# A change to a kernel

A Trainium2 kernel in raw Bass. Each change is traced through the code before it is run; then its result is given, and at the end why.

## The inputs

From the reference program:

~~~python
D_MODEL = 1024
BATCH = 1
SEQ = 256
DEPTH = 2
GRID_W = 64
CTX_LEN = 256
N_MOD = 9
NA_HEADS = 8
HEAD_DIM = 64
NA_WIDTH = NA_HEADS * HEAD_DIM
NA_KH = 8
NA_KW = 16
POOL_GROUPS = 4
POOL_CH = 128
POOL_WIDTH = POOL_GROUPS * POOL_CH
POOL_WINDOWS = (2, 4, 8, 16)
MIX_WIDTH = NA_WIDTH + POOL_WIDTH
IN_WIDTH = 3 * NA_WIDTH + POOL_WIDTH
D_FF = 2816
ROPE_THETA = 10000.0
ROPE_PAIRS = HEAD_DIM // 4
RMS_EPS = 1e-6
NEG_INF = -1e30
DEPTH_2 = 4
CHUNK = 64
N_MIXERS = 3
N_GLA = (DEPTH_2 + 2) // 3
N_MLA = (DEPTH_2 + 1) // 3
N_CONV = DEPTH_2 // 3
ALPHA = (2 * DEPTH_2) ** 0.25
BETA = (8 * DEPTH_2) ** -0.25
LN_EPS = 1e-5
PLE_DIM = 256
D_FF_2 = 4 * D_MODEL
MAX_OFFSET = 4096
GLA_HEADS = 4
GLA_DK = D_MODEL // 2 // GLA_HEADS
GLA_DV = D_MODEL // GLA_HEADS
GLA_GATE_RANK = 16
GLA_TAU = 16.0
GLA_HK = GLA_HEADS * GLA_DK
GLA_HV = GLA_HEADS * GLA_DV
GLA_SPLITS = [GLA_HK, 2 * GLA_HK, 2 * GLA_HK + GLA_HV, 2 * GLA_HK + GLA_HV + D_MODEL]
MLA_HEADS = 8
MLA_NOPE = 128
def setup_inputs(seed=0):
    out = dict(first_inputs(seed))
    for name, value in second_inputs(seed + 1).items():
        if name != "x":
            out[name + "_2"] = value
    return out
def setup_inputs(seed=0):
    import zlib
    import numpy as np
    out = dict(_drawn_inputs(seed))
    spreads = {}
    factors = {'b_mod': 3.867,
     'na_rpb': 8.0,
     'pool_scale': 3.437,
     'gla_b_gate_2': 7.887,
     'gla_norm_g_2': 8.0,
     'mla_q_norm_2': 8.0,
     'mla_kv_norm_2': 8.0}
    for name, (base, spread) in spreads.items():
        noise = np.random.default_rng([zlib.crc32(name.encode()), seed]).standard_normal(out[name].shape)
        drawn = base * np.exp(spread * noise) if base else spread * noise
        out[name] = __import__('jax').numpy.asarray(drawn.astype(out[name].dtype))
    for name, factor in factors.items():
        out[name] = (out[name] * factor).astype(out[name].dtype)
    return out
~~~

## The kernel

This version passes the check below. Parts that the changes do not touch are left out, as marked.

~~~python
from contextlib import ExitStack
import numpy as np
import concourse.bass as bass
from concourse import mybir
F32 = mybir.dt.float32
F32R = mybir.dt.float32r
I32 = mybir.dt.int32
ALU = mybir.AluOpType
ACT = mybir.ActivationFunctionType
AX = mybir.AxisListType
P = 128
D = 1024
DK = D // P
T = 256
TT = 2 * T
DEPTH = 2
# ... lines 17 to 22 left out
NA_HEADS, HEAD_DIM, NA_KH, NA_KW = 8, 64, 8, 16
NA_WIDTH = NA_HEADS * HEAD_DIM
POOL_WINDOWS = (2, 4, 8, 16)
ROPE_PAIRS = HEAD_DIM // 4
NEG = -1e30
ALPHA = (2 * DEPTH_2) ** 0.25
CHUNK = 64
GLA_HEADS, GLA_DK, GLA_DV, GLA_RANK, GLA_TAU = 4, 128, 256, 16, 16.0
MLA_HEADS, MLA_NOPE, MLA_ROPE, MLA_V = 8, 128, 64, 128
# ... lines 32 to 34 left out
RAW, CUT = 4, 2
SC = 256
MOD_SLOTS = N_MOD * D // SC
class Signal:
    def __init__(self, sem):
        self.sem, self.n = sem, 0
class Counts:
    def __init__(self, a, d, h=0, l=0, v=0, slot=0):
        self.a, self.d, self.h, self.l, self.v, self.slot = a, d, h, l, v, slot
# ... lines 44 to 49 stand in the diff
    "slot_used",
    "act_evicted",
    "dve_evicted",
    "hidden_hi",
    "hidden_lo",
    "mod_rows",
    "mod_turned",
# ... lines 57 to 65 left out
        self.lo_ready = Signal(sems["lo_ready"])
        self.hi_ready = Signal(sems["hi_ready"])
        self.slot_used = Signal(sems["slot_used"])
        self.act_evicted = Signal(sems["act_evicted"])
        self.dve_evicted = Signal(sems["dve_evicted"])
        self.hidden_hi = Signal(sems["hidden_hi"])
        self.hidden_lo = Signal(sems["hidden_lo"])
        self.mod_rows = Signal(sems["mod_rows"])
        self.mod_turned = Signal(sems["mod_turned"])
        self.mod_done = Signal(sems["mod_done"])
# ... lines 76 to 80 left out
def constants():
# ... lines 82 to 86 left out
    for p in range(P):
# ... lines 88 to 91 left out
        first = (d % (2 * ROPE_PAIRS)) < ROPE_PAIRS
# ... lines 93 to 112 left out
    first = np.ones((P, GLA_HEADS * T), np.float32)
# ... lines 114 to 118 left out
    half = MLA_ROPE // 2
# ... lines 120 to 130 left out
COL = {}
# ... lines 132 to 134 left out
def build(nc, A, out, upto=99):
    with ExitStack() as ctx:
# ... lines 137 to 142 left out
        xt = sb("xt", [P, DK, TT])
        a_hi = sb("a_hi", [P, DK, TT], F32R)
        a_lo = sb("a_lo", [P, DK, TT], F32R)
        w_raw = sb("w_raw", [P, RAW, DK, SC])
        w_hi = sb("w_hi", [P, CUT, DK, SC], F32R)
        w_lo = sb("w_lo", [P, CUT, DK, SC], F32R)
        tmp_g = sb("tmp_g", [P, 2, TT])
        tmp_y = sb("tmp_y", [P, 2, TT])
        r_tmp = sb("r_tmp", [P, TT])
# ... lines 152 to 155 left out
        ones = sb("ones", [P, P])
        fac = sb("fac", [P, DK, 2])
# ... lines 158 to 161 left out
        bank = [ctx.enter_context(nc.psum_tensor(f"bank{i}", [P, 512], F32)) for i in range(8)]
# ... lines 163 to 183 left out
            bias = sb("bias", [P, 2, NA_HEADS, T], F32, h)
# ... lines 185 to 242 left out
        rpb_pad = nc.dram_tensor("rpb_pad", [DEPTH, NA_HEADS * (2 * NA_KH - 1), 127], F32)
        total = []
        def walk(who, e):
            S = Signals(sems)
            pe, act, dve, pool, sp = (who == x for x in ("pe", "act", "dve", "pool", "sp"))
            at = Place()
            h_hi_f = h_hi[:].rearrange("p a t -> p (a t)")
            h_lo_f = h_lo[:].rearrange("p a t -> p (a t)")
            z_f = z[:].rearrange("p a t -> p (a t)")
            xt_f = xt[:].rearrange("p a t -> p (a t)")
            def val(n, i, step):
                return n if i is None else i * step + n
            def part(flat, col, i, step, n):
                return flat[:, col:col + n] if i is None else flat[:, bass.ds(i * step + col, n)]
            def border():
                if pe or act or dve or pool:
                    for s in (S.act, S.dve, S.pe, S.pool, S.act_evicted, S.dve_evicted, S.hidden_hi, S.hidden_lo, S.mod_rows, S.mod_done):
                        if s.n and not (pe and s is S.pe):
# ... lines 261 to 272 stand in the diff
                dst = w_raw[:, n % RAW, 0:kt, 0:width] if view is None else view(w_raw[:, n % RAW, :, :])
                s = src()
                if n >= RAW:
                    count = val(2 * (n - RAW + 1), i, 2 * step)
                    if i is not None:
                        count = e.snap(count)
                    e.wait_ge(S.lo_ready.sem, count)
                e.dma_start(dst, s).then_inc(landed[n % RAW], 16)
            def cut(m, i=None, step=0):
                if total and m >= total[0]:
                    return
                for half in range(2):
                    c = slice(half * P, half * P + P)
                    raw, hi, lo = w_raw[:, m % RAW, :, c], w_hi[:, m % CUT, :, c], w_lo[:, m % CUT, :, c]
                    if act:
                        if half == 0:
                            e.wait_ge(landed[m % RAW], val(16 * (m // RAW + 1), i, 16 * step // RAW))
                        if m >= CUT:
                            e.wait_ge(S.slot_used.sem, val(2 * (m - CUT) + half + 1, i, 2 * step))
                        e.activation(hi, raw, ACT.Copy).then_inc(S.hi_ready.sem, 1)
                    if dve:
                        e.wait_ge(S.hi_ready.sem, val(2 * m + half + 1, i, 2 * step))
                        e.tensor_tensor(lo, raw, hi.bitcast(F32), ALU.subtract).then_inc(S.lo_ready.sem, 1)
            def ahead(n, i, step):
                cut(n + CUT, i, step)
            def three(dst, hi, lo, rhs_hi, rhs_lo, start, stop):
# ... lines 299 to 305 stand in the diff
                    for k in range(kt):
                        r_hi, r_lo = rhs(k0 + k)
                        mm = three(dst, w_hi[:, n % CUT, k, m * P:m * P + P], w_lo[:, n % CUT, k, m * P:m * P + P],
                                   r_hi, r_lo, first and k == 0, last and k == kt - 1)
                    mm.then_inc(S.slot_used.sem, halves)
            def matrix(w):
                return w.rearrange("(k p) m -> p k m", p=P)
            def mod_rows(n, i, step, j, per):
                layer, ms = at.mod_layer, at.mod_slot + j
                w = matrix(A["w_mod"][layer])
                b, count = bank[4 + j % 2][0:4, 0:SC], S.mod_rows.n + j
                load(n, i, step, lambda: w[:, :, ms * SC:ms * SC + SC] if i is None
                     else w[:, :, bass.ds(e.snap(i * (per * SC) + ms * SC), SC)])
                if pe:
                    if count > 1:
                        e.wait_ge(S.mod_rows.sem, val(count - 1, i, per))
                    e.wait_ge(S.lo_ready.sem, val(2 * n + 2, i, 2 * step))
                    for k in range(DK):
                        e.matmul(b, c_cut[:, k, :], w_hi[:, n % CUT, k, :], start=k == 0, stop=False)
                        mm = e.matmul(b, c_cut[:, k, :], w_lo[:, n % CUT, k, :], start=False, stop=k == DK - 1)
                    mm.then_inc(S.slot_used.sem, 2)
                ahead(n, i, step)
                if dve:
                    e.wait_ge(S.slot_used.sem, val(2 * n + 2, i, 2 * step))
                    if count > 1:
                        e.wait_ge(S.mod_turned.sem, val(count - 1, i, per))
                    e.tensor_copy(rows_mod[:, j % 2, :], b).then_inc(S.mod_rows.sem, 1)
            def mod_turn(i, j, per):
                t = (at.mod_layer * MOD_SLOTS + at.mod_slot + j) * 2
                b, count = bank[6 + j % 2], S.mod_rows.n + j
                if pe:
                    e.wait_ge(S.mod_rows.sem, val(count + 1, i, per))
                    if count > 1:
                        e.wait_ge(S.mod_done.sem, val(2 * count - 2, i, 2 * per))
                    for m in range(2):
                        mm = e.matmul(b[:, 2 * m:2 * m + 2], rows_mod[:, j % 2, m * P:m * P + P], mod_sum[:, :], start=True, stop=True)
                    mm.then_inc(S.mod_turned.sem, 1)
                if act:
                    e.wait_ge(S.mod_turned.sem, val(count + 1, i, per))
                    for m in range(2):
                        e.activation(part(mod[:], 2 * (t + m), i, 4 * per, 2), b[:, 2 * m:2 * m + 2], ACT.Identity,
                                     bias=part(cols[:], COL["b_mod"] + t + m, i, 2 * per, 1)).then_inc(S.mod_done.sem, 1)
            def mods_done(count):
                S.mod_rows.n += count
                S.mod_turned.n += count
                S.mod_done.n += 2 * count
                at.mod_slot += count
# ... lines 353 to 359 stand in the diff
                            mod_turn(i, j - 1, per)
                    mod_turn(i, per - 1, per)
                rep(passes, body)
                at.slot += passes * per
                mods_done(passes * per)
# ... lines 365 to 371 stand in the diff
                if dve and mod_per:
                    e.wait_ge(S.dve.sem, S.dve.n)
                if pe:
# ... lines 375 to 382 stand in the diff
                            if mod_per:
                                mod_rows(n, i, step, p * mod_per + g, per * mod_per)
                                n += 1
                            col = first_col + p * SC
                            load(n, i, step, lambda: wm[:, k0:k0 + kt, col:col + SC] if i is None
                                 else wm[:, k0:k0 + kt, bass.ds(e.snap(i * (per * SC) + col), SC)], kt)
# ... lines 389 to 395 stand in the diff
                            n += 1
                        evict(i, p, per, lambda m: val(2 * n - 1 + m, i, 2 * step), b)
# ... lines 398 to 404 stand in the diff
                    mods_done(mod_per * pairs)
            def hidden_at(flat, p, m, i, per, n):
                return part(flat, (2 * p + m) * n, i, 2 * per * n, n)
            def cut_hidden(i, p, per, n, base):
                for m in range(2):
                    if act:
                        e.wait_ge(S.dve_evicted.sem, val(base[0] + 2 * p + m + 1, i, 2 * per))
                        e.activation(hidden_at(h_hi_f, p, m, i, per, n), tmp_y[:, m, 0:n], ACT.Copy).then_inc(S.hidden_hi.sem, 1)
                for m in range(2):
                    if dve:
                        e.wait_ge(S.hidden_hi.sem, val(base[1] + 2 * p + m + 1, i, 2 * per))
                        e.tensor_tensor(hidden_at(h_lo_f, p, m, i, per, n), tmp_y[:, m, 0:n],
                                        hidden_at(h_hi_f, p, m, i, per, n).bitcast(F32), ALU.subtract).then_inc(S.hidden_lo.sem, 1)
            def gate_up(w, t0, pairs, n, mod_per):
# ... lines 419 to 424 stand in the diff
                if pe:
                    e.wait_ge(S.act_evicted.sem, S.act_evicted.n)
                    e.wait_ge(S.dve_evicted.sem, S.dve_evicted.n)
# ... lines 428 to 438 stand in the diff
                                 else wm[:, :, bass.ds(e.snap(i * (per * SC) + col), SC)])
                            if pe:
# ... lines 441 to 450 stand in the diff
                                    e.wait_ge(S.dve_evicted.sem, val(base.d + 2 * p - 1 + m, i, 2 * per))
                                    e.activation(tmp_g[:, m, 0:n], bank[m][:, 0:n], ACT.Silu).then_inc(S.act_evicted.sem, 1)
                        if dve:
                            for m in range(2):
                                e.wait_ge(S.slot_used.sem, val(2 * s + m + 1, i, 2 * step))
                                e.wait_ge(S.act_evicted.sem, val(base.a + 2 * p + m + 1, i, 2 * per))
                                e.wait_ge(S.hidden_hi.sem, val(base.h + 2 * p - 1 + m, i, 2 * per))
                                e.wait_ge(S.hidden_lo.sem, val(base.l + 2 * p - 1 + m, i, 2 * per))
# ... lines 459 to 465 stand in the diff
                for s in (S.act_evicted, S.dve_evicted, S.hidden_hi, S.hidden_lo):
                    s.n += 2 * pairs
                if mod_per:
                    mods_done(mod_per * pairs)
            def to_z(n, add=False):
                def evict(i, p, per, used, b):
                    for m in range(2):
                        dst = part(z_f, (2 * p + m) * TT, i, 2 * per * TT, n)
                        if act and not add:
                            e.wait_ge(S.slot_used.sem, used(m))
                            e.activation(dst, b[m][:, 0:n], ACT.Copy).then_inc(S.act_evicted.sem, 1)
                        if dve and add:
                            e.wait_ge(S.slot_used.sem, used(m))
                            e.tensor_tensor(dst, dst, b[m][:, 0:n], ALU.add).then_inc(S.dve_evicted.sem, 1)
                return evict
            def residual_to_z(i, p, per, used, b):
# ... lines 482 to 488 left out
            def copy_to(flat, width, n, scale=1.0, func=ACT.Copy):
                def evict(i, p, per, used, b):
# ... lines 491 to 496 left out
            def a_op(n):
                return lambda k: (a_hi[:, k, 0:n], a_lo[:, k, 0:n])
            def token_major(w, first_col, slots, n, dst):
# ... lines 500 to 504 left out
                for s in range(slots):
                    nn = at.slot
                    load(nn, None, 0, lambda: wm[:, :, first_col + s * SC:first_col + (s + 1) * SC])
                    if pe:
# ... lines 509 to 511 left out
                        for t in range(tb):
                            for k in range(DK):
                                x_hi, x_lo = (x[:, k, t * P:t * P + P] for x in (a_hi, a_lo))
                                v_hi, v_lo = (x[:, nn % CUT, k, :] for x in (w_hi, w_lo))
                                mm = three(bank[t][:, 0:SC], x_hi, x_lo, v_hi, v_lo, k == 0, k == DK - 1)
                        mm.then_inc(S.slot_used.sem, 2)
                    ahead(nn, None, 0)
                    if dve:
                        e.wait_ge(S.slot_used.sem, 2 * nn + 2)
                        for t in range(tb):
# ... lines 522 to 541 stand in the diff
                    e.activation(r_tmp[:, 0:n], bank[6][:, 0:n], ACT.Sqrt, bias=stat[:, eps:eps + 1], scale=scale).then_inc(S.act.sem, 1)
                S.act.n += 1
                if dve:
                    e.wait_ge(S.act.sem, S.act.n)
                    e.reciprocal(r_tmp[:, 0:n], r_tmp[:, 0:n]).then_inc(S.dve.sem, 1)
                S.dve.n += 1
            def vec(name, row, n=1):
                return cols[:, COL[name] + row:COL[name] + row + n]
            def streams(n):
                return [(s, slice(s * T, s * T + T)) for s in range(n // T)]
            def factor(layer, g_row, chunk, add, times):
                if dve:
                    g = vec("norm_g", (layer * 6 + g_row) * DK, DK).unsqueeze(2).to_broadcast([P, DK, 2])
                    e.scalar_tensor_tensor(out=fac[:, :, :], in0=mod_vec(layer, chunk), scalar=add if add else times,
# ... lines 556 to 603 stand in the diff
                w_gu, w_d = A["w_ffn_gate_up"][layer, f], A["w_ffn_down"][layer, f]
                for j, (t0, tiles) in enumerate(parts):
                    gate_up(w_gu, t0, tiles // 2, n, (mod_a, mod_b)[j])
                    if pe:
                        e.wait_ge(S.hidden_lo.sem, S.hidden_lo.n)
                    if dve:
# ... lines 610 to 617 stand in the diff
                first = {"act": S.act.n, "dve": S.dve.n, "pe": S.pe.n}
                order = {"act": [], "dve": [], "pe": []}
                for t in range(U + 2):
                    if t < U:
                        order["pe"].append(("scores", t))
                        order["act"] += [("copy", t)] * (units[t]["biased"] < units[t]["keys"])
                        order["dve"] += [("bias", t)] * (units[t]["biased"] > 0) + [("max", t)]
# ... lines 625 to 641 left out
                for kind, u in order.get(who, []):
# ... lines 643 to 647 left out
                    if kind == "scores":
# ... lines 649 to 651 left out
                        for j, (lhs, rhs) in enumerate(x["scores"]):
                            mm = e.matmul(s_bank[:, 0:n], lhs, rhs, start=j == 0, stop=j == len(x["scores"]) - 1)
# ... lines 654 to 662 left out
                        e.tensor_tensor(pr[:, 0:b], s_bank[:, 0:b], x["bias"], ALU.add).then_inc(S.dve.sem, 1)
# ... lines 664 to 861 left out
            def mix(layer, last):
# ... lines 863 to 871 left out
                for qt in range(2):
                    for half in range(2):
                        qrow = 2 * qt + half
                        for kr in range(ROWS):
                            src = bass.AP(tensor=rpb_pad, offset=(layer * rpb_rows + NA_KH - 1 + kr - qrow) * 127,
# ... lines 877 to 882 left out
                gemm(w, [(0, DK)], 2, 2, a_op(n), copy_to(ut[:].rearrange("p a t -> p (a t)"), TT, n), S.act_evicted,
                     first_col=3 * NA_WIDTH)
# ... lines 885 to 887 left out
                base_p, base_d = S.pe.n, S.dve.n
# ... lines 889 to 916 left out
                if not last:
                    units = []
                    for h in range(NA_HEADS):
                        rows = slice((h % 2) * HEAD_DIM, (h % 2 + 1) * HEAD_DIM)
                        for q in range(2):
                            units.append(dict(head=h, q=q, keys=T, biased=0, bias=None,
                                              scores=[(qk[rows, h // 2, T + q * P:T + q * P + P], qk[rows, 4 + h // 2, T:TT])]))
                    e_border()
                    attention(units, lambda x, kb: (v_na[:, 2 + kb, x["head"] * HEAD_DIM:(x["head"] + 1) * HEAD_DIM], (x["head"] % 2) * HEAD_DIM),
# ... lines 926 to 932 stand in the diff
                    border()
            def pe_wait_all():
                if pe:
# ... lines 936 to 989 stand in the diff
                    if act:
                        for m in range(2):
                            e.wait_ge(S.slot_used.sem, used(m))
                            e.wait_ge(S.dve_evicted.sem, val(base.d + 2 * p - 1 + m, i, 2 * per))
                            e.activation(tmp_g[:, m, 0:T], b[m][:, 0:T], ACT.Relu).then_inc(S.act_evicted.sem, 1)
                    if dve:
                        for m in range(2):
                            e.wait_ge(S.act_evicted.sem, val(base.a + 2 * p + m + 1, i, 2 * per))
                            e.wait_ge(S.hidden_hi.sem, val(base.h + 2 * p - 1 + m, i, 2 * per))
                            e.wait_ge(S.hidden_lo.sem, val(base.l + 2 * p - 1 + m, i, 2 * per))
                            e.tensor_tensor(tmp_y[:, m, 0:T], tmp_g[:, m, 0:T], tmp_g[:, m, 0:T], ALU.mult).then_inc(S.dve_evicted.sem, 1)
                    cut_hidden(i, p, per, T, (base.d, base.h))
                gemm(A["mlp_w1_2"][i], [(0, DK)], 16, 4, a_op(T), squared_relu, S.act_evicted)
                for s in (S.dve_evicted, S.hidden_hi, S.hidden_lo):
# ... lines 1004 to 1011 stand in the diff
                load(n, None, 0, lambda: src, view=view)
                if pe:
                    e.wait_ge(S.lo_ready.sem, 2 * n + 2)
                    hi, lo = view(w_hi[:, n % CUT, :, :]), view(w_lo[:, n % CUT, :, :])
                    for dst, ops in tiles:
                        for k in range(kt):
                            mm = three(dst, *ops(hi, lo, k), k == 0, k == kt - 1)
                    mm.then_inc(S.slot_used.sem, 2)
# ... lines 1020 to 1026 left out
            def ple(i):
                base_p = S.pe.n
                for k in range(2):
                    if pe:
                        side_wait()
                        for b in range(2):
                            mm = e.transpose(bank[4 + k][:, b * P:b * P + P], p_in[:, b, k * P:k * P + P], eye[:, :])
# ... lines 1034 to 1057 left out
                base = Counts(a=S.act_evicted.n, d=S.dve_evicted.n, v=S.dve.n)
                def gated(i, p, per, used, b):
                    for m in range(2):
                        if act:
                            e.wait_ge(S.slot_used.sem, used(m))
                            e.wait_ge(S.dve_evicted.sem, base.d + 2 * p - 1 + m)
                            e.activation(tmp_g[:, m, 0:T], b[m][:, 0:T], ACT.Sigmoid).then_inc(S.act_evicted.sem, 1)
                        if dve:
                            t = 2 * p + m
                            e.wait_ge(S.act_evicted.sem, base.a + t + 1)
                            e.tensor_tensor(tmp_y[:, m, 0:T], tmp_g[:, m, 0:T], pj[:, t, :], ALU.mult).then_inc(S.dve_evicted.sem, 1)
                            e.wait_ge(S.dve_evicted.sem, base.d + t + 1)
                            e.tensor_tensor(xt[:, t, 0:T], xt[:, t, 0:T], tmp_y[:, m, 0:T], ALU.add).then_inc(S.dve.sem, 1)
                gemm(A["ple_w_gate_2"][i], [(0, DK)], 4, 4, a_op(T), gated, S.act_evicted)
                S.dve_evicted.n += 8
# ... lines 1073 to 1079 stand in the diff
                    if act:
                        e.wait_ge(S.dve.sem, base_d + k + 1)
                        e.activation(a_hi[:, k, 0:T], src(k), ACT.Copy).then_inc(S.act.sem, 1)
                    if dve:
                        e.wait_ge(S.act.sem, base_a + k + 1)
                        e.tensor_tensor(a_lo[:, k, 0:T], src(k), a_hi[:, k, 0:T].bitcast(F32), ALU.subtract).then_inc(S.dve.sem, 1)
# ... lines 1086 to 1094 left out
            def gla(j):
# ... lines 1096 to 1107 left out
                if pe:
                    side_wait()
                    for k in range(DK):
                        mm = e.matmul(bank[6][0:GLA_RANK, 0:T], w_glr[:, k, :], xt[:, k, 0:T], start=k == 0, stop=k == DK - 1)
# ... lines 1112 to 1117 left out
                for h in range(GLA_HEADS):
                    if pe:
                        e.wait_ge(S.dve.sem, S.dve.n)
                        mm = e.matmul(bank[4 + h % 2][:, (h // 2) * T:(h // 2) * T + T], w_gate[:, h * P:h * P + P], g_rank[:, :],
# ... lines 1122 to 1125 left out
                if act:
                    e.wait_ge(S.pe.sem, S.pe.n)
                    for h in range(GLA_HEADS):
                        e.activation(e_l[:, h, :], bank[4 + h % 2][:, (h // 2) * T:(h // 2) * T + T], ACT.Identity,
                                     bias=vec("gla_b_gate_2", j * GLA_HEADS + h)).then_inc(S.act.sem, 1)
# ... lines 1131 to 1493 left out
    arrays, A = {}, {}
# ... lines 1495 to 1497 left out
        A[name] = nc.dram_tensor(f"in_{name}", a.shape, mybir.dt.from_np(a.dtype), kind="ExternalInput").ap()
# ... lines 1499 to 1502 left out
~~~

## The check

Each version is built for the chip and then run in the instruction-level simulator with its race detector on. The run must end, and the outputs must be finite and agree with the reference within bounds. A version can fail by a data race, a semaphore race, a deadlock, NaN or inf, wrong values, a read of memory that it has not written, or a refusal by the build. The simulator fills memory that was never written with NaN and refuses most reads of bytes that still belong to an earlier tile. The race detector takes semaphore waits and drains, with what follows from them, as order. Queue order serves between TensorE's matmuls and transposes, except in the row-tile case below; on another engine it does not order a compute instruction's write after an earlier compute instruction's read, whatever the distance. It also counts as data races, when nothing orders them, two engines on one PSUM bank and 32-partition quadrant, reads included; two matmuls from different row tiles of one tiling mode into one bank and quadrant; and two Pool instructions in which different Q7 cores both read or both write the same 16 partitions, the cores being counted from each operand's start partition. A wait on an engine's compute instruction covers its earlier compute instructions. Most reads of SBUF or PSUM bytes last written under another tensor's name are refused, padding included.

## Change 1, to the kernel above

~~~diff
--- before.py
+++ after.py
@@ -44,6 +44,8 @@
 class Place:
     def __init__(self):
         self.slot, self.side, self.mod_layer, self.mod_slot = 0, 0, 0, 0
+        self.a_ready = None
+        self.x_ready = None
 SIGNALS = (
     "lo_ready",
     "hi_ready",
@@ -261,12 +263,17 @@
                             e.wait_ge(s.sem, s.n)
                     if at.slot and not pe:
                         e.wait_ge(S.slot_used.sem, 2 * at.slot)
-            def rep(times, body):
+            def rep(times, body, peel=False):
+                if times == 1 or peel:
+                    body(None, 0)
+                    times, start = times - 1, 1
+                else:
+                    start = 0
                 if times == 1:
-                    body(None)
-                elif pe or act or dve or sp:
+                    body(None, start)
+                elif times and (pe or act or dve or sp):
                     with e.Fori(0, times) as i:
-                        body(i)
+                        body(i, start)
             def load(n, i, step, src, kt=DK, width=SC, view=None):
                 if not sp:
                     return
@@ -299,7 +306,19 @@
                 e.matmul(dst, hi, rhs_hi, start=start, stop=False)
                 e.matmul(dst, hi, rhs_lo, start=False, stop=False)
                 return e.matmul(dst, lo, rhs_hi, start=False, stop=stop)
-            def slot_products(n, i, step, kt, k0, rhs, dsts, first=True, last=True):
+            def slot_products(n, i, step, kt, k0, rhs, dsts, first=True, last=True, ready=None):
+                if ready:
+                    for k in range(kt):
+                        e.wait_ge(S.dve.sem, ready[k])
+                        r_hi, r_lo = rhs(k0 + k)
+                        for m, dst in enumerate(dsts):
+                            if k == 0:
+                                e.wait_ge(S.lo_ready.sem, 2 * n + m + 1)
+                            mm = three(dst, w_hi[:, n % CUT, k, m * P:m * P + P], w_lo[:, n % CUT, k, m * P:m * P + P],
+                                       r_hi, r_lo, first and k == 0, last and k == kt - 1)
+                            if k == kt - 1:
+                                mm.then_inc(S.slot_used.sem, 1)
+                    return
                 halves = 2 // len(dsts)
                 for m, dst in enumerate(dsts):
                     e.wait_ge(S.lo_ready.sem, val(2 * n + m + halves, i, 2 * step))
@@ -353,7 +372,7 @@
                 if at.mod_slot == MOD_SLOTS:
                     at.mod_layer, at.mod_slot = at.mod_layer + 1, 0
             def mods(passes, per):
-                def body(i):
+                def body(i, first):
                     for j in range(per):
                         mod_rows(at.slot + j, i, per, j, per)
                         if j:
@@ -365,7 +384,8 @@
             def mod_vec(layer, chunk):
                 o = (layer * N_MOD + chunk) * DK * 2
                 return mod[:, o:o + 2 * DK].rearrange("p (k s) -> p k s", s=2)
-            def gemm(w, kgs, pairs, per, rhs, evict, by, mod_per=0, first_col=0):
+            def gemm(w, kgs, pairs, per, rhs, evict, by, mod_per=0, first_col=0, sums=None):
+                ready, at.a_ready = at.a_ready, None
                 each = len(kgs) + mod_per
                 step = per * each
                 base = by.n
@@ -375,8 +395,8 @@
                     e.wait_ge(S.act_evicted.sem, S.act_evicted.n)
                     e.wait_ge(S.dve_evicted.sem, S.dve_evicted.n)
                 wm = matrix(w) if sp else None
-                def body(i):
-                    for p in range(per):
+                def body(i, start):
+                    for p in range(start * per, (start + 1) * per):
                         n = at.slot + p * each
                         b = bank[2 * (p % 2):2 * (p % 2) + 2]
                         for g, (k0, kt) in enumerate(kgs):
@@ -389,7 +409,10 @@
                             if pe:
                                 if g == 0 and (p >= 2 or i is not None):
                                     e.wait_ge(by.sem, val(base + 2 * (p - 1), i, 2 * per))
-                                slot_products(n, i, step, kt, k0, rhs, b_ap(b), g == 0, g == len(kgs) - 1)
+                                slot_products(n, i, step, kt, k0, rhs, b_ap(b), g == 0, g == len(kgs) - 1,
+                                              ready if p == 0 and g == 0 and i is None else None)
+                            if sums and g == 0 and p:
+                                sums(p - 1)
                             ahead(n, i, step)
                             if mod_per:
                                 mod_turn(i, p * mod_per + g, per * mod_per)
@@ -398,7 +421,9 @@
                 width = rhs(0)[0].shape[-1]
                 def b_ap(b):
                     return [x[:, 0:width] for x in b]
-                rep(pairs // per, body)
+                rep(pairs // per, body, peel=ready is not None)
+                if sums:
+                    sums(pairs - 1)
                 at.slot += pairs * each
                 by.n += 2 * pairs
                 if mod_per:
@@ -419,6 +444,7 @@
                 per = 1 if mod_per else 2
                 each = 2 + mod_per
                 step = per * each
+                ready, at.a_ready = at.a_ready, None
                 wm = matrix(w) if sp else None
                 if dve and mod_per:
                     e.wait_ge(S.dve.sem, S.dve.n)
@@ -428,11 +454,12 @@
                 base = Counts(a=S.act_evicted.n, d=S.dve_evicted.n, h=S.hidden_hi.n, l=S.hidden_lo.n, slot=at.slot)
                 def body(i, p0, per):
                     for p in range(p0, p0 + per):
+                        first = ready if p == 0 and i is None else None
                         s = base.slot + p * each - 1
                         for half in range(2):
                             s += 1
                             if mod_per:
-                                mod_rows(s, i, step, half, 2)
+                                mod_rows(s, i, step, 2 * p + half, 2 * per)
                                 s += 1
                             col = half * D_FF + t0 * P + p * SC
                             load(s, i, step, lambda: wm[:, :, col:col + SC] if i is None
@@ -441,10 +468,11 @@
                                 by, b0 = (S.dve_evicted, base.d) if half else (S.act_evicted, base.a)
                                 e.wait_ge(by.sem, val(b0 + 2 * p, i, 2 * per))
                                 slot_products(s, i, step, DK, 0, lambda k: (a_hi[:, k, 0:n], a_lo[:, k, 0:n]),
-                                              [bank[2 * half][:, 0:n], bank[2 * half + 1][:, 0:n]])
+                                              [bank[2 * half][:, 0:n], bank[2 * half + 1][:, 0:n]],
+                                              ready=None if half else first)
                             ahead(s, i, step)
                             if mod_per:
-                                mod_turn(i, half, 2)
+                                mod_turn(i, 2 * p + half, 2 * per)
                             if act and half == 0:
                                 for m in range(2):
                                     e.wait_ge(S.slot_used.sem, val(2 * s + m + 1, i, 2 * step))
@@ -459,7 +487,7 @@
                                 e.tensor_tensor(tmp_y[:, m, 0:n], tmp_g[:, m, 0:n], bank[2 + m][:, 0:n],
                                                 ALU.mult).then_inc(S.dve_evicted.sem, 1)
                         cut_hidden(i, p, per, n, (base.d, base.h))
-                rep(pairs // per, lambda i: body(i, 0, per))
+                rep(pairs // per, lambda i, start: body(i, start * per, per), peel=ready is not None)
                 if pairs % per:
                     body(None, pairs - 1, 1)
                 at.slot += pairs * each
@@ -522,20 +550,32 @@
                             e.tensor_copy(dst(t, s), bank[t][:, 0:SC]).then_inc(S.dve_evicted.sem, 1)
                     S.dve_evicted.n += tb
                     at.slot += 1
+            def column_sum(src, k, tiles, n, square, ready=None):
+                if square:
+                    if act:
+                        if k >= 2:
+                            e.wait_ge(S.pe.sem, S.pe.n - 1)
+                        if ready:
+                            e.wait_ge(ready[0].sem, ready[1])
+                        e.activation(tmp_g[:, k % 2, 0:n], src(k), ACT.Square).then_inc(S.act.sem, 1)
+                    S.act.n += 1
+                if pe:
+                    if square or not ready:
+                        e.wait_ge(S.act.sem, S.act.n)
+                    else:
+                        e.wait_ge(ready[0].sem, ready[1])
+                    e.matmul(bank[6][:, 0:n], ones[:, :], tmp_g[:, k % 2, 0:n] if square else src(k),
+                             start=k == 0, stop=k == tiles - 1).then_inc(S.pe.sem, 1)
+                S.pe.n += 1
             def column_sums(src, tiles, n, square):
-                base = S.pe.n
                 for k in range(tiles):
-                    if square:
-                        if act:
-                            if k >= 2:
-                                e.wait_ge(S.pe.sem, base + k - 1)
-                            e.activation(tmp_g[:, k % 2, 0:n], src(k), ACT.Square).then_inc(S.act.sem, 1)
-                        S.act.n += 1
-                    if pe:
-                        e.wait_ge(S.act.sem, S.act.n)
-                        e.matmul(bank[6][:, 0:n], ones[:, :], tmp_g[:, k % 2, 0:n] if square else src(k),
-                                 start=k == 0, stop=k == tiles - 1).then_inc(S.pe.sem, 1)
-                S.pe.n += tiles
+                    column_sum(src, k, tiles, n, square)
+            def z_sums(n, by, square):
+                base = by.n
+                def sums(p):
+                    for m in range(2):
+                        column_sum(lambda k: z[:, k, 0:n], 2 * p + m, DK, n, square, (by, base + 2 * p + m + 1))
+                return sums
             def inverse_root(n, scale, eps):
                 if act:
                     e.wait_ge(S.pe.sem, S.pe.n)
@@ -556,48 +596,63 @@
                                            in1=g, op0=ALU.add if add else ALU.mult, op1=ALU.mult).then_inc(S.dve.sem, 1)
                 S.dve.n += 1
             def pre_norm(layer, g_row, chunk, n):
-                border()
-                column_sums(lambda k: xt[:, k, 0:n], DK, n, True)
+                if at.x_ready:
+                    for k in range(DK):
+                        column_sum(lambda k: xt[:, k, 0:n], k, DK, n, True, (S.dve, at.x_ready[k]))
+                else:
+                    border()
+                    column_sums(lambda k: xt[:, k, 0:n], DK, n, True)
+                at.x_ready = None
                 inverse_root(n, 1.0, 0)
                 factor(layer, g_row, chunk + 1, 1.0, None)
                 if dve:
                     e.wait_ge(S.dve.sem, S.dve.n)
                 shift = mod_vec(layer, chunk)
                 tiles = [(k, s, c) for k in range(DK) for s, c in streams(n)]
-                base_a, base_d = S.act.n, S.dve.n
-                for j, (k, s, c) in enumerate(tiles):
-                    if dve:
-                        e.scalar_tensor_tensor(out=z[:, k, c], in0=xt[:, k, c], scalar=fac[:, k, s:s + 1],
-                                               in1=r_tmp[:, c], op0=ALU.mult, op1=ALU.mult).then_inc(S.dve.sem, 1)
-                    if act:
-                        e.wait_ge(S.dve.sem, base_d + j + 1)
-                        e.activation(a_hi[:, k, c], z[:, k, c], ACT.Identity, bias=shift[:, k, s:s + 1]).then_inc(S.act.sem, 1)
-                for j, (k, s, c) in enumerate(tiles):
-                    if dve:
-                        e.wait_ge(S.act.sem, base_a + j + 1)
-                        e.scalar_tensor_tensor(out=a_lo[:, k, c], in0=z[:, k, c], scalar=shift[:, k, s:s + 1],
-                                               in1=a_hi[:, k, c].bitcast(F32), op0=ALU.add,
-                                               op1=ALU.subtract).then_inc(S.dve.sem, 1)
-                S.act.n += len(tiles)
-                S.dve.n += 2 * len(tiles)
-                if pe:
-                    e.wait_ge(S.dve.sem, S.dve.n)
+                lag = len(tiles) // DK + 1
+                scaled, done = {}, {}
+                for j in range(len(tiles) + lag):
+                    if j < len(tiles):
+                        k, s, c = tiles[j]
+                        if dve:
+                            e.scalar_tensor_tensor(out=z[:, k, c], in0=xt[:, k, c], scalar=fac[:, k, s:s + 1],
+                                                   in1=r_tmp[:, c], op0=ALU.mult, op1=ALU.mult).then_inc(S.dve.sem, 1)
+                        S.dve.n += 1
+                        if act:
+                            e.wait_ge(S.dve.sem, S.dve.n)
+                            e.activation(a_hi[:, k, c], z[:, k, c], ACT.Identity, bias=shift[:, k, s:s + 1]).then_inc(S.act.sem, 1)
+                        S.act.n += 1
+                        scaled[j] = S.act.n
+                    if j >= lag:
+                        k, s, c = tiles[j - lag]
+                        if dve:
+                            e.wait_ge(S.act.sem, scaled[j - lag])
+                            e.scalar_tensor_tensor(out=a_lo[:, k, c], in0=z[:, k, c], scalar=shift[:, k, s:s + 1],
+                                                   in1=a_hi[:, k, c].bitcast(F32), op0=ALU.add,
+                                                   op1=ALU.subtract).then_inc(S.dve.sem, 1)
+                        S.dve.n += 1
+                        done[k] = S.dve.n
+                at.a_ready = done
             def post_norm(layer, g_row, chunk, n, times):
                 border()
-                column_sums(lambda k: z[:, k, 0:n], DK, n, True)
                 inverse_root(n, 1.0, 0)
                 factor(layer, g_row, chunk, None, times)
-                base = S.dve.n
-                tiles = [(k, s, c) for k in range(DK) for s, c in streams(n)]
                 if dve:
                     e.wait_ge(S.dve.sem, S.dve.n)
-                    for k, s, c in tiles:
+                tiles = [(k, s, c) for k in range(DK) for s, c in streams(n)]
+                base = S.dve.n
+                for j in range(len(tiles) + 1):
+                    if dve and j < len(tiles):
+                        k, s, c = tiles[j]
                         e.scalar_tensor_tensor(out=z[:, k, c], in0=z[:, k, c], scalar=fac[:, k, s:s + 1],
                                                in1=r_tmp[:, c], op0=ALU.mult, op1=ALU.mult).then_inc(S.dve.sem, 1)
-                    for j, (k, s, c) in enumerate(tiles):
-                        e.wait_ge(S.dve.sem, base + j + 1)
+                    if dve and j:
+                        k, s, c = tiles[j - 1]
+                        e.wait_ge(S.dve.sem, base + max(2 * j - 2, 1))
                         e.tensor_tensor(xt[:, k, c], xt[:, k, c], z[:, k, c], ALU.add).then_inc(S.dve.sem, 1)
                 S.dve.n += 2 * len(tiles)
+                each = n // T
+                at.x_ready = [min(base + 2 * ((k + 1) * each - 1) + 3, S.dve.n) for k in range(DK)]
             def ffn(layer, f, n, mod_a, mod_down, mod_b):
                 pre_norm(layer, 4 * f, 6 * f, n)
                 parts = [(0, 16), (16, FT - 16)] if n == TT else [(0, FT)]
@@ -610,8 +665,9 @@
                         e.wait_ge(S.act_evicted.sem, S.act_evicted.n)
                     kgs = [(k, min(DK, tiles - k)) for k in range(0, tiles, DK)]
                     rhs = (lambda k: (h_hi_f[:, k * n:k * n + n], h_lo_f[:, k * n:k * n + n]))
-                    gemm(w_d[t0 * P:(t0 + tiles) * P, :], kgs, 4, 4, rhs, to_z(n, add=j > 0),
-                         S.dve_evicted if j else S.act_evicted, mod_per=0 if j else mod_down)
+                    by = S.dve_evicted if j else S.act_evicted
+                    gemm(w_d[t0 * P:(t0 + tiles) * P, :], kgs, 4, 4, rhs, to_z(n, add=j > 0), by, mod_per=0 if j else mod_down,
+                         sums=z_sums(n, by, True) if j == len(parts) - 1 else None)
                 post_norm(layer, 4 * f + 1, 6 * f + 2, n, 0.5)
             def attention(units, v_of, p_buf, pt_buf, finish, vm):
                 U = len(units)
@@ -926,7 +982,7 @@
                               prob, probT, lambda x, buf: buf[:, x["head"] // 2, T:TT], 2)
                 pool_products(layer, n)
                 e_border()
-                gemm(A["w_out"][layer], [(0, DK)], 4, 4, a_op(n), to_z(n), S.act_evicted)
+                gemm(A["w_out"][layer], [(0, DK)], 4, 4, a_op(n), to_z(n), S.act_evicted, sums=z_sums(n, S.act_evicted, True))
                 post_norm(layer, 3, 5, n, 1.0)
             def e_border():
                 if not pool:
@@ -936,54 +992,54 @@
                     e.wait_ge(S.dve.sem, S.dve.n)
             def cut_x():
                 border()
-                base_a = S.act.n
-                for j in range(4):
-                    k = slice(2 * j, 2 * j + 2)
+                done = []
+                for k in range(DK):
                     if act:
                         e.activation(a_hi[:, k, 0:T], xt[:, k, 0:T], ACT.Copy).then_inc(S.act.sem, 1)
-                    if dve:
-                        e.wait_ge(S.act.sem, base_a + j + 1)
+                    S.act.n += 1
+                    if dve:
+                        e.wait_ge(S.act.sem, S.act.n)
                         e.tensor_tensor(a_lo[:, k, 0:T], xt[:, k, 0:T], a_hi[:, k, 0:T].bitcast(F32), ALU.subtract).then_inc(S.dve.sem, 1)
-                S.act.n += 4
-                S.dve.n += 4
-                if pe:
-                    e.wait_ge(S.dve.sem, S.dve.n)
+                    S.dve.n += 1
+                    done.append(S.dve.n)
+                at.a_ready = done
             def layer_norm(i, j):
                 border()
-                column_sums(lambda k: z[:, k, 0:T], DK, T, False)
                 base_d = S.dve.n
                 for k in range(DK):
                     if dve:
-                        e.wait_ge(S.pe.sem, S.pe.n)
                         e.tensor_tensor(z[:, k, 0:T], z[:, k, 0:T], bank[6][:, 0:T], ALU.subtract).then_inc(S.dve.sem, 1)
                 S.dve.n += DK
-                if act or pe:
-                    e.wait_ge(S.dve.sem, S.dve.n)
-                column_sums(lambda k: z[:, k, 0:T], DK, T, True)
+                for k in range(DK):
+                    if pe and k == 0:
+                        e.wait_ge(S.dve.sem, S.dve.n)
+                    column_sum(lambda k: z[:, k, 0:T], k, DK, T, True, (S.dve, base_d + k + 1))
                 inverse_root(T, 1.0, 1)
                 row = (i * 2 + j) * DK
-                base_a, base_d = S.act.n, S.dve.n
                 if dve:
                     e.wait_ge(S.dve.sem, S.dve.n)
-                for k in range(DK):
-                    if dve:
-                        e.scalar_tensor_tensor(out=z[:, k, 0:T], in0=z[:, k, 0:T], scalar=vec("ln_g_2", row + k), in1=r_tmp[:, 0:T],
-                                               op0=ALU.mult, op1=ALU.mult).then_inc(S.dve.sem, 1)
-                    if act:
-                        e.wait_ge(S.dve.sem, base_d + k + 1)
-                        e.activation(a_hi[:, k, 0:T], z[:, k, 0:T], ACT.Identity, bias=vec("ln_b_2", row + k)).then_inc(S.act.sem, 1)
-                if dve:
-                    for k in range(DK):
-                        e.wait_ge(S.dve.sem, base_d + k + 1)
-                        e.tensor_scalar(xt[:, k, 0:T], z[:, k, 0:T], vec("ln_b_2", row + k), None, ALU.add).then_inc(S.dve.sem, 1)
-                    for k in range(DK):
-                        e.wait_ge(S.act.sem, base_a + k + 1)
-                        e.scalar_tensor_tensor(out=a_lo[:, k, 0:T], in0=z[:, k, 0:T], scalar=vec("ln_b_2", row + k),
-                                               in1=a_hi[:, k, 0:T].bitcast(F32), op0=ALU.add, op1=ALU.subtract).then_inc(S.dve.sem, 1)
-                S.act.n += DK
-                S.dve.n += 3 * DK
-                if pe:
-                    e.wait_ge(S.dve.sem, S.dve.n)
+                scaled, done = {}, {}
+                for k in range(DK + 2):
+                    if k < DK:
+                        if dve:
+                            e.scalar_tensor_tensor(out=z[:, k, 0:T], in0=z[:, k, 0:T], scalar=vec("ln_g_2", row + k), in1=r_tmp[:, 0:T],
+                                                   op0=ALU.mult, op1=ALU.mult).then_inc(S.dve.sem, 1)
+                        S.dve.n += 1
+                        if act:
+                            e.wait_ge(S.dve.sem, S.dve.n)
+                            e.activation(a_hi[:, k, 0:T], z[:, k, 0:T], ACT.Identity, bias=vec("ln_b_2", row + k)).then_inc(S.act.sem, 1)
+                            e.activation(xt[:, k, 0:T], z[:, k, 0:T], ACT.Identity, bias=vec("ln_b_2", row + k)).then_inc(S.act.sem, 1)
+                        S.act.n += 2
+                        scaled[k] = S.act.n - 1
+                    if k >= 2:
+                        m = k - 2
+                        if dve:
+                            e.wait_ge(S.act.sem, scaled[m])
+                            e.scalar_tensor_tensor(out=a_lo[:, m, 0:T], in0=z[:, m, 0:T], scalar=vec("ln_b_2", row + m),
+                                                   in1=a_hi[:, m, 0:T].bitcast(F32), op0=ALU.add, op1=ALU.subtract).then_inc(S.dve.sem, 1)
+                        S.dve.n += 1
+                        done[m] = S.dve.n
+                at.a_ready = done
             def mlp(i):
                 base = Counts(a=S.act_evicted.n, d=S.dve_evicted.n, h=S.hidden_hi.n, l=S.hidden_lo.n)
                 def squared_relu(i, p, per, used, b):
@@ -1004,8 +1060,12 @@
                     s.n += 32
                 if pe:
                     e.wait_ge(S.hidden_lo.sem, S.hidden_lo.n)
-                gemm(A["mlp_w2_2"][i], [(8 * g, 8) for g in range(4)], 4, 2,
-                     lambda k: (h_hi_f[:, k * T:k * T + T], h_lo_f[:, k * T:k * T + T]), residual_to_z, S.dve_evicted)
+                if dve:
+                    e.wait_ge(S.act.sem, S.act.n)
+                    e.wait_ge(S.dve.sem, S.dve.n)
+                gemm(A["mlp_w2_2"][i], [(8 * g, 8) for g in range(4)], 4, 4,
+                     lambda k: (h_hi_f[:, k * T:k * T + T], h_lo_f[:, k * T:k * T + T]), residual_to_z, S.dve_evicted,
+                     sums=z_sums(T, S.dve_evicted, False))
             def wide_slot(src, kt, width, tiles):
                 n = at.slot
                 view = lambda t: t.rearrange("p k c -> p (k c)")[:, 0:kt * width].rearrange("p (k c) -> p k c", c=width)
@@ -1073,7 +1133,7 @@
                 S.dve.n += 8
             def out_product(w):
                 e_border()
-                gemm(w, [(0, DK)], 4, 4, a_op(T), residual_to_z, S.dve_evicted)
+                gemm(w, [(0, DK)], 4, 4, a_op(T), residual_to_z, S.dve_evicted, sums=z_sums(T, S.dve_evicted, False))
             def a_from(src, base_d):
                 base_a = S.act.n
                 for k in range(DK):
~~~

### Trace

1. Hunks in order.
 - `Place` gains `a_ready` and `x_ready`.
 - `rep` peels its first trip and passes `start`.
 - `slot_products` gains a k-outer path waiting on `S.dve` per k.
 - `mods` takes the new argument.
 - `gemm` takes `ready`, `start` and `sums`.
 - `gate_up` takes `ready` and reindexes its mods to `2 * p + half`.
 - `column_sum` (tmp_g, bank 6, `S.act`, `S.pe`) and `z_sums` are new.
 - `pre_norm` may skip `border` and interleaves its a_lo writes; `post_norm` drops its sums and interleaves its xt adds.
 - `ffn`, `mix`, `mlp` and `out_product` pass `sums`.
 - `cut_x` works by single k. In `layer_norm` xt moves to ACT.
 - `mlp` gains DVE waits and `per` 4.

2. `rep`, one trip (4 pairs, per 4): `body(None, 0)`, then times = 0, and `elif times` skips the loop. For 16 pairs, per 4, peeled: `body(None, 0)` takes p 0..3, then `Fori(0, 3)` runs with start 1 and p 4..7. At i = 0, p = 4 the slot is at.slot + 4 and the eviction wait is base + 6, which is pairs 0 to 2 evicted; pair 4 reuses pair 2's banks. At i = 2, p = 7 the pair is 15. With two trips the second is `body(None, 1)`. The indices are linear in p and agree.

3. `gate_up` with mods, per 1, 8 pairs: the peeled trip has j = 0, 1. In the loop p = 1, so j = 2, 3 with stride 2: `count = S.mod_rows.n + j` goes on from 2, and columns go on through `ms = at.mod_slot + j`. With an odd pair count and per 2 (11 pairs) there is one peeled trip, four loop trips, then `body(None, 10, 1)`. These close.

4. The k-outer path: at k = 0 it waits `2 * n + m + 1` on `lo_ready`, the old value since halves is 1 with two dsts. The dsts are different banks, so their accumulation groups do not clear each other's bits (the Trainium skill's PSUM page puts the zero region at one bank). Each m increments `slot_used` once, in order, two in all. All eight k are waited on in the first pair, and later PE work follows on the queue.

5. Does `pre_norm` publish correct thresholds? With TT there are 16 tiles and lag 3. ACT waits on the current `S.dve.n` for z. The a_lo step waits `scaled[j - lag]`, the ACT that wrote that a_hi, which itself waited for z. `done[k]` is overwritten by the second stream, so both streams are covered. The drain trips j = 16..18 finish tiles 13..15.

6. `post_norm` order on DVE: scale 0 is 1, scale 1 is 2, add 0 is 3, scale 2 is 4, add 1 is 5. The wait `base + max(2 * j - 2, 1)` gives 1 for add 0, 2 for add 1, and 30 for add 15, whose scale is number 30. Add j is 2j + 3, except the last, which is 32; `min(..., S.dve.n)` gives exactly that. `x_ready` is correct.

7. Without `border`, is `pre_norm` safe? tmp_g: its last readers are PE sums, and ACT waited on `S.pe` in post_norm's `inverse_root`. r_tmp: ACT Sqrt rewrites it after DVE reads, but ACT's k = 7 Square waited on `x_ready[7]`, every DVE instruction. fac: DVE rewrites it after waiting for that Sqrt, so the order follows transitively. z: `e.wait_ge(S.dve.sem, S.dve.n)` stands before it. a_hi and a_lo: their PE readers were covered by `slot_used` in post_norm's border. Bank 6: PE's first matmul waits for a Square issued after the old Sqrt, and the next reader waits on `S.pe`.

8. Sums inside gemm, 4 pairs. PE: products 0, products 1, sums 0, products 2, sums 1, products 3, sums 2, sums 3. ACT: evict 0, Square k = 0 and 1, cut, evict 1, Square k = 2 and so on. At k = 2, `S.pe.n - 1` is base + 1, the matmul that read tmp_g slot 0. Could this cycle? With one k-group per pair, products 2 need the cut made in pair 0's `ahead` and evict 0, both ahead of ACT's wait on sums 0. Sums 0 needs only products 1 before it and Squares already queued. With DVE eviction, ACT waits for evict p - 1, whose earlier cuts have their hi parts already issued on ACT. No cycle.

9. Do mods share bank 6 with open sums? `mod_turn` writes `bank[6 + j % 2]`. With n == TT there are two parts: sums only in the second, where `mod_per` is 0. Earlier mod reads by ACT precede the Square that PE waits for. With n == T one part takes both `mod_down` and sums; a nonzero `mod_down` there would clear and overwrite the sum. The calls of `ffn` are left out, so this stays open, though a late call would have no mods left to make.

10. tmp_g inside sums against `gate_up`: DVE's multiply reads tmp_g, and ACT's `cut_hidden` waits on `dve_evicted` for it before any Square. Closed. The mean sums have PE read z after `by` reaches `base + 2 * p + m + 1`. `residual_to_z` is left out, but `by` counts two per pair in gemm.

11. `layer_norm`: DVE reads bank 6 after `border`, which waits on `S.pe`. PE rewrites bank 6 only after `if pe and k == 0` waits for all eight subtractions. Squares wait per k. z scaling follows the Sqrt wait, so the Squares are done.

12. xt is now written by ACT after a_hi, and `scaled[k] = S.act.n - 1` covers only a_hi. Who reads xt next? In `mlp`, DVE waits `S.act.n` before the residual, which also guards z against ACT's reads. In `ple`, DVE's add waits on `act_evicted` from a Sigmoid later on ACT, and a wait covers earlier instructions. `cut_x` begins with a border, so gla's PE read of xt after it is covered.

13. The removed PE waits on `S.dve.n` in `cut_x` and the norms move to the next gemm or `gate_up`. A mixer whose first use of a_lo is `wide_slot` or `token_major` would lack that wait: `wide_slot` waits only on `lo_ready`, cut earlier. The first lines of the mixers and of `token_major` are left out. The printed consumers (mlp, ple, ffn) all reach gemm or `gate_up` first; `ple`'s transposes use banks 4 and 5, free since the border.

14. Forecast: no printed line leads to a fault. The riskiest new access is pre_norm's rewriting of r_tmp and fac without a border, closed by the wait on `at.x_ready[k]` whose last value is the whole count. The residual risk is a first reader of a_lo in an unprinted mixer, which would be a data race.

Verdict before the run: it passes the check (chance of passing: 77 in 100).

### Result

The version passed the check.

## Why change 1 passed

A near version failed with a data race:

~~~text
RaceCondition: Single-core race (core 0)
READ(r_tmp) without proper synchronization with prior op WRITE(r_tmp) which is DVE instruction #105, but this READ is only synchronized with DVE instructions through #98.
Prior Instruction I-24646 : DVE TensorCopy wait:S[mod_turned]>=R[DVE_tmp_24643] out=[dt.float32@r_tmp_set:[[512, 4], [1, 256]]] in=[dt.float32@bank4_set:[[512, 4], [1, 256]]]  update:S[mod_rows]++1
[cut]
~~~

From that version to this one:

~~~diff
--- before.py
+++ after.py
@@ -460,5 +460,5 @@
                             s += 1
                             if mod_per:
-                                mod_rows(s, i, step, half, 2)
+                                mod_rows(s, i, step, 2 * p + half, 2 * per)
                                 s += 1
                             col = half * D_FF + t0 * P + p * SC
@@ -473,5 +473,5 @@
                             ahead(s, i, step)
                             if mod_per:
-                                mod_turn(i, half, 2)
+                                mod_turn(i, 2 * p + half, 2 * per)
                             if act and half == 0:
                                 for m in range(2):
~~~

The place that could most easily have broken is `gate_up` with mods, where peeling splits one run of pairs between an unrolled trip and a `Fori`. The trip register i restarts at 0 after the peel, and `mods_done` raises `S.mod_rows.n` and `at.mod_slot` only after all pairs. The peeled work therefore has to enter through j. In the passing version it does: `mod_rows(s, i, step, 2 * p + half, 2 * per)` gives j = 0, 1 in the peeled trip (p = 0) and j = 2, 3 plus 2i in the loop (p = 1, per = 1).

The near version passes `half, 2`, so the loop starts again at j = 0, 1. PE's `val(count + 1, i, per)` on `S.mod_rows`, and DVE's wait on `S.mod_turned`, are then two too low, and the first mod slots are computed again.

The message fits. A DVE TensorCopy out of bank 4, which is j even in `e.tensor_copy(rows_mod[:, j % 2, :], b)`, with a register in its wait, writes r_tmp's storage as #105, while the reader is ordered only through #98. The reader is not named; it is likely `mod_turn`'s matmul on `rows_mod`.

The deciding rule is from the code: a threshold must reach the increment of the access that it has to follow, with the peeled trip's increments counted in.

On a chip. No chip run of this version is shown, and a pass in the simulator leaves that open.

The trace in hindsight. The forecast was right. Step 3 decided it: in the loop p = 1, j = 2, 3 with stride 2, so `count` goes on from 2. It does not carry this on to the waits on `S.mod_rows` and `S.mod_turned`, which the near version shows to be the danger. The final step names a different riskiest place, `pre_norm` without its border. Step 7 discusses r_tmp without its other user: the message places the rows copied from bank 4 in `r_tmp_set`, and the declaration of `rows_mod` is left out. Steps 9 and 13 rest on left-out calls and first lines, step 12 partly on gla's. The pass settles for the checker both open doubts, a nonzero `mod_down` beside open sums and an unseen first reader of a_lo.

To carry over. When a loop's first trip is peeled and the loop register restarts at 0, check that every helper called in the body takes its index, and so its wait thresholds, from the shifted position, not only the slots and columns of the main product.
